# A change to a kernel

A Trainium2 kernel in Tile. Each change is traced through the code before it is run; then its result is given, and at the end why.

## The inputs

From the reference program:

~~~python
D_MODEL = 1024
BATCH = 1
SEQ = 512
DEPTH = 2
N_EVEN = (DEPTH + 1) // 2
N_ODD = DEPTH // 2
MIX_WIDTH = 1024
A_GROUPS = 4
A_GROUP_DIM = 128
A_WIDTH = A_GROUPS * A_GROUP_DIM
CHUNK = 128
SGU_LN_EPS = 1e-5
B_HEADS = 8
B_HEAD_DIM = 64
B_WIDTH = B_HEADS * B_HEAD_DIM
DECAY_LORA = 64
ICLR_LORA = 64
GATE_LORA = 128
B_IN = 3 * B_WIDTH + DECAY_LORA + ICLR_LORA + GATE_LORA
RWKV_GN_EPS = 64e-5
IN0 = 2 * A_WIDTH + B_IN
C_HEADS = 8
C_KV_HEADS = 2
C_GROUP = C_HEADS // C_KV_HEADS
C_HEAD_DIM = 64
C_WIDTH = C_HEADS * C_HEAD_DIM
KV_WIDTH = C_KV_HEADS * C_HEAD_DIM
N_BRANCH = 3
CMP_LEN = 32
CMP_STRIDE = 16
CMP_HIDDEN = 256
SLC_BLK = 64
SEL_TOPK = 8
WIN = 512
QBLK = 128
ROT_DIM = C_HEAD_DIM // 4
ROPE_THETA = 500000.0
D_WIDTH = 512
CONV_W = 3
IN1 = C_WIDTH + 6 * KV_WIDTH + C_HEADS * N_BRANCH + 3 * D_WIDTH
FFN_DIM = 2816
N_EXPERTS = 8
TOP_K = 2
EXPERT_DIM = 1408
MOE_BLK = 256
NORM_EPS = 1e-6
NEG_INF = -1e30
FORCE_BONUS = 1e6
~~~

The reference program's inputs, by name, type and shape:

~~~text
x: float32 [1, 512, 1024]
e_norm_mix: float32 [1, 1024]
e_w_in: float32 [1, 1024, 2816]
sgu_ln_g: float32 [1, 512]
sgu_ln_b: float32 [1, 512]
sgu_w: float32 [1, 4, 128, 128]
sgu_b: float32 [1, 4, 128]
rwkv_mu: float32 [1, 1792]
rwkv_w0: float32 [1, 512]
rwkv_w2: float32 [1, 64, 512]
rwkv_a0: float32 [1, 512]
rwkv_a2: float32 [1, 64, 512]
rwkv_g2: float32 [1, 128, 512]
rwkv_k_k: float32 [1, 512]
rwkv_k_a: float32 [1, 512]
rwkv_r_k: float32 [1, 8, 64]
rwkv_gn_g: float32 [1, 512]
rwkv_gn_b: float32 [1, 512]
e_w_out: float32 [1, 1024, 1024]
e_norm_ffn: float32 [1, 1024]
ffn_w_gate: float32 [1, 1024, 2816]
ffn_w_up: float32 [1, 1024, 2816]
ffn_w_down: float32 [1, 2816, 1024]
o_norm_mix: float32 [1, 1024]
o_w_in: float32 [1, 1024, 2840]
nsa_cmp_pos_k: float32 [1, 32, 64]
nsa_cmp_pos_v: float32 [1, 32, 64]
nsa_cmp_k_w1: float32 [1, 2048, 256]
nsa_cmp_k_w2: float32 [1, 256, 64]
nsa_cmp_v_w1: float32 [1, 2048, 256]
nsa_cmp_v_w2: float32 [1, 256, 64]
conv_w: float32 [1, 3, 512]
o_w_out: float32 [1, 1024, 1024]
o_norm_ffn: float32 [1, 1024]
moe_router: float32 [1, 1024, 8]
moe_router_b: float32 [1, 8]
moe_w_gate: float32 [1, 8, 1024, 1408]
moe_w_up: float32 [1, 8, 1024, 1408]
moe_w_down: float32 [1, 8, 1408, 1024]
final_norm: float32 [1024]
~~~

## The kernel

This version passes the check below. Parts that the changes do not touch are left out, as marked.

~~~python
import math
from contextlib import ExitStack
import numpy as np
import concourse.bass as bass
import concourse.tile as tile
from concourse import mybir
F32 = mybir.dt.float32
F32R = mybir.dt.float32r
BF16 = mybir.dt.bfloat16
I32 = mybir.dt.int32
AF = mybir.ActivationFunctionType
ALU = mybir.AluOpType
# ... lines 13 to 15 left out
D = 1024
NTB = 4
# ... lines 18 to 20 left out
WBUFS = 3
# ... lines 22 to 47 left out
        self.tiles = tiles
# ... lines 49 to 51 left out
class Body:
    def __init__(self, ctx, tc, I, out):
        self.ctx, self.tc, self.nc, self.I, self.out = ctx, tc, tc.nc, I, out
# ... lines 55 to 57 left out
        self.wp = pool("weights", WBUFS)
        self.wi, self.wj, self.wx_bufs, self.wx_pairs, self.wx, self.xw = 0, 0, 0, 0, None, None
        self.sm = pool("small", 4)
# ... lines 61 to 63 left out
        for tb in range(NTB):
# ... lines 65 to 77 left out
        self.junk = self.cp.tile([128, D], BF16, name="junk")
        self.eps = self.cp.tile([128, 1], F32, name="eps")
        nc.gpsimd.memset(self.eps, 1e-6)
        self.warm = self.cp.tile([128, 1], F32, name="warm")
# ... lines 82 to 85 left out
    def psum(self):
        return self.pm.tile([128, 512], F32, name="pmm")
# ... lines 88 to 90 left out
    def unit(self, dram, sub=None, with_raw=False, room=None, raw=None):
# ... lines 92 to 96 left out
        wp, bufs = (self.wp, WBUFS) if self.wj % (WBUFS + self.wx_pairs) < WBUFS else (self.wx, self.wx_pairs)
        self.wj += 1
        hi = wp.tile([128, 1024], F32R, name="whi", bufs=bufs)
# ... lines 100 to 104 left out
        mm = self.nc.tensor.matmul
        mm(ps, lh, rh, start=start, stop=False)
        mm(ps, lh, rl, start=False, stop=False)
        mm(ps, ll, rh, start=False, stop=stop)
    def extra_weights(self, ctx, raws, pairs):
        self.wi, self.wj, self.wx_bufs, self.wx_pairs = 0, 0, raws, pairs
        self.wx = ctx.enter_context(self.tc.tile_pool(name="weights_x", bufs=raws))
# ... lines 112 to 114 left out
    def square_half(self, tb, nh):
        ss = self.sm.tile([128, 1], F32, name="ss")
# ... lines 117 to 119 left out
    def mean_half(self, tb):
        ss, pre = self.square_half(tb, 0), self.sm.tile([128, 1], F32, name="pre")
        self.nc.vector.tensor_scalar(pre, ss, 1.0 / D, 1e-6, op0=ALU.mult, op1=ALU.add)
        return pre
    def root(self, tb, pre):
        rs = self.square_half(tb, 1)
        self.nc.scalar.activation(rs, rs, AF.Sqrt, bias=pre, scale=1.0 / D)
# ... lines 127 to 132 left out
    def norm_steps(self, grow, room):
# ... lines 134 to 144 left out
        def step(tb, nh):
# ... lines 146 to 148 left out
            rs = self.root(tb, pre[tb])
# ... lines 150 to 170 left out
        ps = self.psum()
# ... lines 172 to 175 left out
    def out_rows(self, w, act, after=None, room=None, ahead=None):
# ... lines 177 to 180 left out
        for tb in range(NTB):
# ... lines 182 to 190 left out
    def out_last(self, w, act, wd, actd):
        nc = self.nc
        halves = [[], []]
# ... lines 194 to 207 left out
        for tb in range(NTB):
# ... lines 209 to 233 left out
    def layer0_mix(self):
        nc, tc, I = self.nc, self.tc, self.I
        with ExitStack() as ctx:
# ... lines 237 to 266 left out
            def out(pb):
                ready = sorted(ya)
                after = None
                if pb == 3:
                    after = self.norm_steps(self.gain_row("e_norm_ffn", wk, tag="kza"), [
                        (wk, dict(tag="gna")), (wk, dict(tag="gka")), (wk, dict(tag="gna")), (self.wp, dict(tag="wraw"))])
# ... lines 273 to 279 left out
    def rwkv_consts(self, cp):
        nc, I = self.nc, self.I
        def load(name, shape, src):
# ... lines 283 to 285 left out
        self.w2a2 = load("w2a2", [128, 512], I["rwkv_w2a2"])
        self.g2 = load("g2", [128, 512], I["rwkv_g2"])
        self.bones = load("bones", [128, 128], I["bones"])
        self.id64 = load("id64", [128, 64], I["id64"])
        self.gmask = load("gmask", [128, 128], I["gmask"])
        self.lmask = load("lmask", [128, 6, 64], I["lmask"])
        nmu = COLS["rwkv_mu"]
        self.omu = cp.tile([128, 14], F32, name="omu")
        nc.vector.tensor_scalar(self.omu, self.cols[:, nmu:nmu + 14], -1.0, 1.0, op0=ALU.mult, op1=ALU.add)
        self.oka = cp.tile([128, 4], F32, name="oka")
        nc.vector.tensor_scalar(self.oka, self.col("rwkv_k_a", 0, 4), -1.0, 1.0, op0=ALU.mult, op1=ALU.add)
# ... lines 297 to 301 left out
        self.ltri = load("ltri", [128, 128], I["tri"])
# ... lines 303 to 306 left out
    def shift(self, ps, j, dst):
        nc = self.nc
        nc.scalar.activation(dst, ps, AF.Copy, scale=self.omu[:, j:j + 1])
        nc.vector.scalar_tensor_tensor(dst[:, 1:T], ps[:, 0:T - 1], self.col("rwkv_mu", j), dst[:, 1:T],
                                       op0=ALU.mult, op1=ALU.add)
    def inv_norm(self, tag, ps, sq, root):
        nc = self.nc
        n = self.sm.tile([128, 8], F32, tag="nrm" + tag, name="nrm", bufs=1)
        for tb in range(NTB):
# ... lines 316 to 318 left out
        nc.vector.reciprocal(n, n)
        nc.vector.tensor_copy(sq.rearrange("p (n j) -> p n j", n=8), n.unsqueeze(2).broadcast_to([128, 8, 64]))
        for tb in range(NTB):
# ... lines 322 to 324 left out
    def rwkv_front(self, wk, pb, rkv, wal):
        nc = self.nc
        V, S, G, mm = nc.vector, nc.scalar, nc.gpsimd, nc.tensor.matmul
# ... lines 328 to 331 left out
        ps = self.prf.tile([128, 512], F32, name="prf")
        mm(ps, self.w2a2[64:128, fs], wal[64:128, :], start=True, stop=True)
        sg = w("sg", (128, 8, 65))
        G.memset(sg[:, :, 0:1], 0.0)
        S.activation(sg[:, :, 1:65], c8(ps), AF.Tanh, bias=self.hwa[:, pb:pb + 1], scale=0.5)
        V.tensor_scalar(sg[:, :, 1:65], sg[:, :, 1:65], 1.0, None, op0=ALU.add)
        cs = w("cs", (128, 8, 65))
        V.tensor_tensor_scan(cs.rearrange("p c s -> p (c s)"), self.msk65.rearrange("p c s -> p (c s)"),
                             sg.rearrange("p c s -> p (c s)"), 0.0, op0=ALU.mult, op1=ALU.add)
        rp = sg[:, :, 1:65]
        S.activation(rp, cs[:, :, 1:65], AF.Exp, scale=0.5 * CDEC)
        P = cs
        S.activation(P, cs, AF.Exp, scale=-0.5 * CDEC)
        Pp, Pc = P[:, :, 0:64], P[:, :, 1:65]
        PC = P[:, :, 64:65].broadcast_to([128, 8, 64])
        ps = self.prf.tile([128, 512], F32, name="prf")
        mm(ps, self.w2a2[0:64, fs], wal[0:64, :], start=True, stop=True)
        a = w("a")
        S.activation(a, ps, AF.Tanh, bias=self.hwa[:, 4 + pb:5 + pb], scale=0.5)
        V.tensor_scalar(a, a, 0.5, 0.5, op0=ALU.mult, op1=ALU.add)
        sq = w("tA")
        S.activation(sq, k, AF.Square, scale=self.col("rwkv_k_k", pb))
        ps = self.prf.tile([128, 512], F32, name="prf")
        pn = self.inv_norm("f", ps, sq, lambda o, i: (S.activation(o, i, AF.Sqrt),
# ... lines 356 to 359 left out
        V.tensor_scalar(ka, a, self.col("rwkv_k_a", pb), self.oka[:, pb:pb + 1], op0=ALU.mult, op1=ALU.add)
# ... lines 361 to 370 left out
        G.tensor_mul(c8(nb2), c8(nb), PC)
        dP = w("dP", (128, 8, 64), bufs=2)
        idb = self.id64.unsqueeze(1).broadcast_to([128, 8, 64])
        G.tensor_tensor(dP, idb, PC, op=ALU.mult)
# ... lines 375 to 377 left out
        G.tensor_mul(c8(k2), c8(kh), PC)
        ps = self.prf.tile([128, 512], F32, name="prf")
        mm(ps, self.bones, bo, start=True, stop=True)
# ... lines 381 to 383 left out
    def rwkv_late(self, wk, pb, fr, gl):
        nc = self.nc
        V, S, G, mm = nc.vector, nc.scalar, nc.gpsimd, nc.tensor.matmul
# ... lines 387 to 414 left out
        for name, src in (("kt", flat(kr[:, 0])), ("nbt", nb2), ("k2t", k2), ("vt", v)):
            ps = rbank()
            turn(ps, src)
            if name == "kt":
                S.activation(kz[:, :, 0, :], c8(ps), AF.Copy)
            else:
                tm[name] = c8(alloc(name))
                S.activation(tm[name], c8(ps), AF.Copy)
# ... lines 423 to 425 left out
        for name, src in (("gn", nb), ("gk", kh)):
# ... lines 427 to 429 left out
            for i, ps in enumerate(pss):
# ... lines 431 to 438 left out
        for i, ps in enumerate(pss):
            S.activation(NB[:, i * 4:i * 4 + 4], quart(ps), AF.Copy)
        Y = c8(alloc("Y"))
        V.tensor_tensor(Y, NT, lm(0), op=ALU.mult)
        V.tensor_add(Y, Y, idb)
        for l in range(1, 6):
# ... lines 445 to 447 left out
            S.activation(X, c8(ps), AF.Copy)
            Nl = c8(alloc("NTl"))
            G.tensor_tensor(Nl, NB, lm(l), op=ALU.mult)
            pss = products(2, lambda x: (x.par, x.et), lambda x: Nl[x.pe, x.hn, :], lambda x: X[x.pe, x.dx, :])
            Tt = c8(alloc("Tt"))
            for i, ps in enumerate(pss):
                V.tensor_tensor(Tt[:, i * 4:i * 4 + 4], quart(ps), idb[:, 0:4], op=ALU.add)
            ps, = products(1, lambda x: (x.par, x.dq), lambda x: Tt[x.tok, x.et, :], lambda x: Y[x.tok, x.dq, :])
            S.activation(Y, c8(ps), AF.Copy)
        ps, = products(1, lambda x: (x.par, x.j), lambda x: BT[x.tok, x.dq, :], lambda x: vt[x.tok, x.j, :])
        S.activation(kz[:, :, 1, :], c8(ps), AF.Copy)
# ... lines 459 to 471 left out
        for i, ps in enumerate(pss):
# ... lines 473 to 475 left out
        for i, ps in enumerate(pss):
            V.tensor_add(odd(RT, i), quart(ps), odd(RT, i))
        def sums(terms):
            pss = [rbank() for _ in range(2)]
            for x in cells:
                o = pss[x.par][half(x.hh), (x.c // 2) * 64:(x.c // 2 + 1) * 64]
                for i, (lhs, rhs) in enumerate(terms):
# ... lines 483 to 487 left out
        for i, ps in enumerate(pss):
            S.activation(odd(H, i), quart(ps), AF.Copy)
# ... lines 490 to 497 left out
        ps = rbank()
# ... lines 499 to 504 left out
        S.activation(y[:, 64:512], ps[:, 64:512], AF.Copy)
        pss = sums(((lambda x: Z[x.tok, x.j, :], lambda x: AbT[x.tok, x.dq, :]),
                    (lambda x: vt[x.tok, x.j, :], lambda x: AkT[x.tok, x.dq, :])))
        for i, ps in enumerate(pss):
            V.tensor_add(odd(c8(y), i), quart(ps), odd(c8(y), i))
        ps = rbank()
        mm(ps, self.bones, y, start=True, stop=True)
        yc = alloc("Tt")
        V.scalar_tensor_tensor(yc, ps, -1.0 / 64, y, op0=ALU.mult, op1=ALU.add)
        S.activation(y, yc, AF.Square)
        ps = rbank()
        pn = self.inv_norm("ab"[pb % 2], ps, y, lambda o, i: S.activation(o, i, AF.Sqrt, bias=self.gneps, scale=1.0 / 64))
        V.scalar_tensor_tensor(yc, yc, self.col("rwkv_gn_g", pb), pn, op0=ALU.mult, op1=ALU.mult)
        V.scalar_tensor_tensor(yc, yc, self.col("rwkv_gn_b", pb), bon, op0=ALU.add, op1=ALU.add)
        ps = rbank()
# ... lines 520 to 522 left out
    def sgu(self, wk, g):
        nc, I = self.nc, self.I
        V, S, G, mm = nc.vector, nc.scalar, nc.gpsimd, nc.tensor.matmul
# ... lines 526 to 531 left out
        G.tensor_tensor(sw, sw, ltri, op=ALU.mult)
# ... lines 533 to 535 left out
        ps = self.psum()
        for tb in range(NTB):
            t = slice(tb * 128, (tb + 1) * 128)
            nc.tensor.transpose(ps[:, t], gv[:, t], self.ident)
        mv = self.sm.tile([128, 4, 2], F32, name="mv", bufs=1)
        for tb in range(NTB):
            st = self.sm.tile([128, 6], F32, name="st", bufs=2)
            V.bn_stats(st, ps[:, tb * 128:(tb + 1) * 128])
            V.bn_aggr(mv[:, tb, :], st)
        sd = self.sm.tile([128, 4], F32, name="sd", bufs=1)
        S.activation(sd, mv[:, :, 1], AF.Sqrt, bias=epsl)
        V.reciprocal(sd, sd)
        vn = wk.tile([128, 4, 128], F32, name="sg")
        for tb in range(NTB):
# ... lines 550 to 552 left out
        V.tensor_tensor(vn, vn, ln[:, 1, :].unsqueeze(1).broadcast_to([128, 4, 128]), op=ALU.add)
# ... lines 554 to 556 left out
        ps = self.psum()
# ... lines 558 to 561 left out
        V.tensor_tensor(c4(gv), c4(ps), ln[:, 2, :].unsqueeze(1).broadcast_to([128, 4, 128]), op=ALU.add)
        V.tensor_mul(gu, gu, gv)
        return self.split_tiles(wk, gu, "ya")
    def ffn(self):
        nc, tc, I = self.nc, self.tc, self.I
        with ExitStack() as ctx:
# ... lines 568 to 571 left out
            for f in range(22):
# ... lines 573 to 585 left out
                acts.append((ah, al))
# ... lines 587 to 595 left out
            for nh in range(2):
                n = slice(nh * 512, (nh + 1) * 512)
                ps = [pd.tile([128, 512], F32, name="pd") for _ in range(NTB)]
                if nh == 1:
                    step = self.norm_steps(self.gain_row("o_norm_mix", wk, bufs=1), [
                        (self.wx, dict(tag="wraw")), (self.wx, dict(tag="wraw")), (self.wx, dict(tag="wraw")),
                        (self.wp, dict(tag="wraw"))])
# ... lines 603 to 615 left out
    def layer1_mix(self):
        nc, tc, I = self.nc, self.tc, self.I
        with ExitStack() as ctx:
# ... lines 619 to 626 left out
            self.grow = self.cp1.tile([128, D], F32, tag="klox", name="grow")
            nc.sync.dma_start(self.grow, I["o_norm_ffn"].broadcast_to([128, D]))
            yd = [self.conv(b) for b in range(3)]
            self.out_rows(I["w_out1a"][0:2], yd[0:2])
            yd.append(self.conv(3))
            yc = []
            for q in range(4):
# ... lines 634 to 636 left out
                yc.append((hi, lo))
            self.out_last(I["w_out1"], yc, I["w_out1a"][2:4], yd[2:4])
    def bank(self, tag, bufs):
        return self.pa.tile([128, 512], F32, name="pa_" + tag, bufs=bufs)
    def nsa_consts(self):
        nc, I, cp = self.nc, self.I, self.cp1
        def load(name, shape, src):
# ... lines 644 to 647 left out
        for i in range(2):
            t = self.wk1.tile([128, T], F32, tag="prob", name="rope", bufs=4)
            nc.sync.dma_start(t, I["rope"][:, i, :])
            self.rope.append(t)
        self.rot = load("rot", [128, 128], I["rot"])
        self.dmask = load("dmask", [128, 512], I["dmask"])
        self.cpos = load("cpos", [128, 2, 16], I["cmp_pos"])
        self.cw2 = load("cw2", [128, 2, 2, 64], I["cmp_w2"])
        self.cmask = load("cmask", [128, 4, 32], I["cmask"])
        self.bmask = load("bmask", [128, 4], I["bmask"])
    def roped(self, ps, q):
        V, S, G = self.nc.vector, self.nc.scalar, self.nc.gpsimd
        S.activation(q, ps, AF.Copy)
        pr = self.bank("sc", 2)
        self.nc.tensor.matmul(pr, self.rot, q, start=True, stop=True)
        dst = self.wk1.tile([128, T], F32, tag="pt", name="roped", bufs=PTB)
        V.tensor_tensor(dst, pr, self.rope[1], op=ALU.mult)
        t = self.wk1.tile([128, T], F32, tag="wB", name="qcos")
        G.tensor_tensor(t, q, self.rope[0], op=ALU.mult)
        V.tensor_add(dst, dst, t)
        return dst
    def stacked(self, src, lo, name):
        nc, cp = self.nc, self.cp1
        out = []
        for g in range(2):
            p = slice(g * 64, g * 64 + 64)
            t = cp.tile([128, T], F32R, name=name + "ab"[g])
            nc.scalar.activation(t[p], src[p], AF.Copy)
            nc.vector.tensor_sub(lo[g][p], src[p], t[p].bitcast(F32))
            out.append(t)
        return out
    def nsa_proj(self):
        nc, I, cp, wk = self.nc, self.I, self.cp1, self.wk1
        V, S, G = nc.vector, nc.scalar, nc.gpsimd
# ... lines 682 to 684 left out
        pss = self.proj_first([self.ahead[0], self.unit(I["w_in1"][1], G, raw=self.ahead[1])], lambda: self.bank("sc", 2))
        other = cp.tile([128, 2, T], F32R, tag="klox", name="klox")
        for i in range(2):
# ... lines 688 to 693 left out
            self.kk.append(kk)
            self.klo.append(lo)
        self.qs, self.qq = [], []
        for b in range(4):
# ... lines 698 to 703 left out
            self.qs.append(q)
            self.qq.append(qq)
# ... lines 706 to 708 left out
        for tb in range(NTB):
            t = slice(tb * 128, (tb + 1) * 128)
            ps = self.psum()
# ... lines 712 to 719 left out
        for j in range(2):
            ps = self.proj_block(unit(9 + j))
            raw = wk.tile([128, T], F32, tag="wA", name="craw")
            S.activation(raw, ps, AF.Copy)
            z = cp.tile([128, 16, 2, 32], F32, name="zc%d" % j)
            G.memset(z[:, :, :, 31:32], 0.0)
            for g in range(2):
# ... lines 727 to 731 left out
                for lh in range(2):
                    V.tensor_tensor(z[:, lh * 8:lh * 8 + 8, g, 0:31], zv[:, :, lh:lh + 31],
                                    self.cpos[:, j, lh * 8:lh * 8 + 8].unsqueeze(2).broadcast_to([128, 8, 31]),
                                    op=ALU.add)
            self.zc.append(z)
    def attend(self, tb):
        nc, wk = self.nc, self.wk1
        V, S, G, mm = nc.vector, nc.scalar, nc.gpsimd, nc.tensor.matmul
# ... lines 740 to 742 left out
        po = self.bank("po", 1)
        for br in range(2):
            sm = self.sm.tile([128, 8], F32, name="smm", bufs=2)
            mn = self.sm.tile([128, 8], F32, name="mn", bufs=2)
            pt = [[wk.tile([128, 2, 4, 128], F32, name="pt", bufs=PTB) for _ in range((tb + 2) // 2)] for _ in range(2)]
            for b in range(4):
                es = []
                for g in range(2):
                    i = b * 2 + g
                    ps = self.bank("sc", 2)
# ... lines 753 to 755 left out
                    V.tensor_tensor_reduce(e[:, 0:n], ps[:, 0:n], self.dmask[:, 512 - n:512], scale=-0.125,
                                           scalar=3e38, op0=ALU.add, op1=ALU.min, accum_out=mn[:, i:i + 1])
                    S.activation(e[:, 0:n], e[:, 0:n], AF.Exp, bias=mn[:, i:i + 1], scale=-1.0,
                                 accum_out=sm[:, i:i + 1])
                    es.append(e)
                rc = sm[:, b * 2:b * 2 + 2]
                V.tensor_scalar(rc, rc, 1e-30, None, op0=ALU.max)
                V.reciprocal(rc, rc)
                for g in range(2):
# ... lines 765 to 767 left out
                    ps = self.bank("tr", 2)
# ... lines 769 to 771 left out
                    for j, d in enumerate(pt[g]):
                        m = min(2, tb + 1 - 2 * j)
                        S.activation(d[:, 0:m, b, :], ps[:, j * 256:j * 256 + m * 128].rearrange("p (k t) -> p k t", k=m),
                                     AF.Copy)
# ... lines 776 to 781 left out
        for i in range(2):
            S.activation(self.acc[i][:, :, t], po[:, i * 256:i * 256 + 256].rearrange("p (b t) -> p b t", b=2), AF.Copy)
    def compress(self):
        nc, I, cp, wk = self.nc, self.I, self.cp1, self.wk1
        V, S, G, mm = nc.vector, nc.scalar, nc.gpsimd, nc.tensor.matmul
        self.kbd = cp.tile([128, 2, 32], F32, name="kbd")
        G.memset(self.kbd, 0.0)
        self.vbd = cp.tile([128, 2, 4, 64], F32, name="vbd")
        for j in range(2):
            ps = self.psum()
# ... lines 792 to 799 left out
            ps = self.psum()
# ... lines 801 to 804 left out
            for g in range(2):
                ps = self.psum()
# ... lines 807 to 811 left out
                else:
                    h4 = wk.tile([128, 2, 4, 32], F32, name="h4")
                    for hb in range(2):
                        G.tensor_copy(h4[:, hb], hid[:, hb, g, :].unsqueeze(1).broadcast_to([128, 4, 32]))
# ... lines 816 to 819 left out
    def attend_cmp(self, tb, po):
        nc, wk = self.nc, self.wk1
        V, S, mm = nc.vector, nc.scalar, nc.tensor.matmul
        t = slice(tb * 128, (tb + 1) * 128)
        ps = self.bank("sc", 2)
# ... lines 825 to 835 left out
        V.tensor_scalar(neg, cm, 1e30, -1e30, op0=ALU.mult, op1=ALU.add)
        V.tensor_tensor(s, s, neg.unsqueeze(1).broadcast_to([128, 8, 32]), op=ALU.add)
        m = self.sm.tile([128, 8], F32, name="cm", bufs=2)
        V.tensor_reduce(m, s, op=ALU.max, axis=AX.X)
        V.tensor_tensor(s, s, m.unsqueeze(2).broadcast_to([128, 8, 32]), op=ALU.subtract)
        S.activation(s, s, AF.Exp)
        V.tensor_tensor(s, s, mk, op=ALU.mult)
        V.tensor_reduce(m, s, op=ALU.add, axis=AX.X)
        V.tensor_scalar(m, m, 1e-30, None, op0=ALU.max)
        V.reciprocal(m, m)
        V.tensor_tensor(m, m, self.gat[:, tb, :, 0], op=ALU.mult)
        V.tensor_tensor(s, s, m.unsqueeze(2).broadcast_to([128, 8, 32]), op=ALU.mult)
        ps = self.bank("tr", 2)
# ... lines 849 to 857 left out
    def conv(self, b):
        nc, I, cp, wk = self.nc, self.I, self.cp1, self.wk1
        V, S, G = nc.vector, nc.scalar, nc.gpsimd
        z = wk.tile([128, T + 2], F32, tag="wA", name="cz")
        G.memset(z[:, 0:2], 0.0)
        pc = self.proj_block(self.unit(I["w_in1"][11 + 3 * b]))
        S.activation(z[:, 2:T + 2], pc, AF.Copy)
# ... lines 865 to 868 left out
        for i in (1, 2):
            V.scalar_tensor_tensor(y, z[:, i:i + T], self.col("conv_w", 4 * i + b), y, op0=ALU.mult, op1=ALU.add)
# ... lines 871 to 873 left out
    def raw_unit(self, dram, hold=None):
        i = self.wi % (WBUFS + self.wx_bufs + (XRAWS if self.xw else 0))
        self.wi += 1
        wp, bufs = ((self.wp, WBUFS) if i < WBUFS else (self.wx, self.wx_bufs) if i < WBUFS + self.wx_bufs
                    else (self.xw, XRAWS))
        raw = wp.tile([128, 1024], F32, name="wraw", bufs=bufs)
# ... lines 880 to 884 left out
    def moe_consts(self, cp):
        nc, I = self.nc, self.I
        self.slot0 = cp.tile([128, 1, 2], I32, name="slot0")
        self.slot = cp.tile([128, 7, 2], I32, name="slot")
        self.row = cp.tile([128, 2, NTB], I32, name="row")
        self.gates = cp.tile([128, NTB], F32, name="gates")
# ... lines 891 to 897 left out
        def load(name, shape, src):
# ... lines 899 to 901 left out
        wr = load("wr", [128, KB, 8], I["w_router"])
        gcol = load("gcol", [128, KB], I["ffn_gain"])
# ... lines 904 to 906 left out
        self.fold = load("fold", [128, 8], I["fold"])
        self.br = load("br", [128, 8], I["b_router"].broadcast_to([128, 8]))
        stri = load("stri", [128, 128], I["stri"])
        self.tie = load("tie", [128, 8, 8], I["tie"])
        self.ebase = load("ebase", [128, 8], I["ebase"])
        self.slots = load("slots", [128, CAP], I["slots"])
        tid = load("tid", [128, NTB], I["tid"])
# ... lines 914 to 921 left out
    def moe(self):
        nc, tc, I = self.nc, self.tc, self.I
        with ExitStack() as ctx:
# ... lines 925 to 928 left out
            bank = lambda: py.tile([128, 512], F32, name="pe")
            self.experts(wk, bank, self.route(rp, bank))
    def router(self, tb, pre):
        nc, V, S, mm = self.nc, self.nc.vector, self.nc.scalar, self.nc.tensor.matmul
        h = self.h[:, tb, :]
        xt = [self.wk1.tile([128, 4, 128], F32, tag="wA", name="xt") for _ in range(2)]
        def turn(half):
            ps = self.bank("tr", 2)
# ... lines 937 to 939 left out
            S.activation(xt[half], ps.rearrange("p (q t) -> p q t", q=4), AF.Copy)
        turn(0)
        rs = self.root(tb, pre)
        x = self.wp.tile([128, D], F32, tag="wraw", name="xs")
        if tb < NTB - 1:
            V.scalar_tensor_tensor(x, h, rs, self.grow, op0=ALU.mult, op1=ALU.mult)
        else:
            for n in (slice(0, 512), slice(512, 1024)):
                nc.gpsimd.tensor_mul(x[:, n], h[:, n], self.grow[:, n])
            V.tensor_scalar(x, x, rs, None, op0=ALU.mult)
# ... lines 950 to 953 left out
        ps = self.bank("tr", 2)
# ... lines 955 to 963 left out
        V.scalar_tensor_tensor(lg, ps[:, 128:136], rs, self.br, op0=ALU.mult, op1=ALU.add)
# ... lines 965 to 967 left out
        V.tensor_tensor(gt, a, b, op=ALU.is_gt)
        V.tensor_tensor(eq, a, b, op=ALU.is_equal)
        V.tensor_tensor(eq, eq, self.tie, op=ALU.mult)
        V.tensor_add(gt, gt, eq)
        V.tensor_reduce(self.rank[:, tb, :], gt, op=ALU.add, axis=AX.X)
        V.tensor_scalar(self.sel[:, tb, :], self.rank[:, tb, :], 2.0, None, op0=ALU.is_lt)
        yield 1
        if tb == 0:
            self.pos = self.bank("po", 1)
# ... lines 977 to 982 left out
        V.scalar_tensor_tensor(key, pos, 1.0, fit, op0=ALU.add, op1=ALU.mult)
        V.tensor_scalar(self.oh0[:, tb, :], self.slots, self.key[:, tb, 0:1], None, op0=ALU.is_equal)
        V.scalar_tensor_tensor(self.rowf[:, tb, :], pos, float(CAP - 1), self.ebase, op0=ALU.min, op1=ALU.add)
        if tb == NTB - 1:
            yield 1
            pi = self.bank("sc", 2)
            self.slot_dots(pi, self.oh0, 0)
            self.slot_rows(pi, self.slot0, 0, 1)
            ps = self.bank("sc", 2)
# ... lines 992 to 999 left out
    def route(self, rp, bank):
        nc, I = self.nc, self.I
        V, S, G, mm = nc.vector, nc.scalar, nc.gpsimd, nc.tensor.matmul
        def new(name, *shape, dtype=F32):
            return rp.tile([128] + list(shape), dtype, name=name)
        slots, identb, lg, rank, sel, fit, key, row, cnt = (
            self.slots, self.identb, self.lg, self.rank, self.sel, self.fit, self.key, self.rowf, self.cnt)
        b4 = [128, NTB, 8]
        pi = bank()
# ... lines 1009 to 1015 left out
        self.pick = []
        zero = new("zero", CAP - 128, dtype=BF16)
        G.memset(zero, 0.0)
        for i in range(3):
            ps = bank()
# ... lines 1021 to 1028 left out
            p = rp.tile([128, T], F32R, name="pick%d" % i)
            S.activation(p, ps, AF.Copy)
            self.pick.append(p)
        m, ex, gate = new("rmx", NTB), new("rex", NTB, 8), new("gate", NTB, 8)
        V.tensor_reduce(m, lg, op=ALU.max, axis=AX.X)
        V.tensor_tensor(ex, lg, m.unsqueeze(2).broadcast_to(b4), op=ALU.subtract)
        S.activation(ex, ex, AF.Exp)
        V.tensor_mul(ex, ex, sel)
        V.tensor_reduce(m, ex, op=ALU.add, axis=AX.X)
        V.reciprocal(m, m)
        V.tensor_tensor(gate, ex, m.unsqueeze(2).broadcast_to(b4), op=ALU.mult)
        gin, tmp, mc, idx = new("gin", NTB, 8), new("tmp", NTB, 8), new("mc", NTB, 8), new("idx", 2, NTB)
        V.tensor_mul(gin, gate, fit)
        for tb in range(NTB):
            nc.sync.dma_start(self.gd[tb * 128:(tb + 1) * 128, :], gin[:, tb, :])
        V.scalar_tensor_tensor(row, row, float(-7 * CAP), fit, op0=ALU.add, op1=ALU.mult)
        for c in range(2):
            V.tensor_scalar(mc, rank, float(c), None, op0=ALU.is_equal)
            V.tensor_mul(tmp, mc, row)
            V.tensor_reduce(idx[:, c, :], tmp[:, :, 0:7], op=ALU.add, axis=AX.X)
        V.tensor_scalar(idx, idx, float(7 * CAP), None, op0=ALU.add)
        V.tensor_copy(self.gates, gin[:, :, 7])
# ... lines 1051 to 1054 left out
    def slot_rows(self, pi, slot, e0, e1):
        for i, n in ((0, 128), (1, CAP - 128)):
            v = pi[0:n, 0:16].rearrange("p (e i) -> p e i", e=8)[:, e0:e1, i]
            self.nc.vector.tensor_scalar(slot[0:n, :, i], v, 256.0, None, op0=ALU.add)
    def experts(self, wk, bank, route):
        nc, tc, I = self.nc, self.tc, self.I
        V, S, G, mm = nc.vector, nc.scalar, nc.gpsimd, nc.tensor.matmul
        if True:
            rest = slice(0, CAP - 128)
            st = {}
            def fetch(e):
                x = wk.tile([128, 2, D], F32, name="xm")
# ... lines 1067 to 1070 left out
                st["m", e] = x
            def load(e):
                x = st["m", e]
                xg = wk.tile([128, KB, 2, 128], F32R, name="xg", bufs=2)
                xr = wk.tile([128, KB, CAP - 128], F32, name="xr", bufs=2)
                for k0 in (0, 4):
                    ps = bank()
# ... lines 1078 to 1080 left out
                    S.activation(xg[:, k0:k0 + 4, 0, :], src, AF.Copy)
                    V.tensor_sub(xg[:, k0:k0 + 4, 1, :], src, xg[:, k0:k0 + 4, 0, :].bitcast(F32))
                ps = bank()
                for kb in range(KB):
                    nc.tensor.transpose(ps[:, kb * 32:kb * 32 + 32], x[rest, 1, kb * 128:(kb + 1) * 128], self.ident[rest, rest])
                S.activation(xr, ps[:, 0:KB * 32].rearrange("p (k s) -> p k s", k=KB), AF.Copy)
                st["x", e] = xg, xr
# ... lines 1088 to 1092 left out
            for e in range(8):
                for g in range(3):
                    src = I["moe_gu"][e * 2 + g] if g < 2 else I["moe_gv"][e]
                    plan.append([src[k] for k in range(KB)])
                plan.append([I["moe_dn"][e * 11 + f] for f in range(11)])
            queue = [(i, k) for i, units in enumerate(plan) for k in range(len(units))]
            room = [WBUFS + 5 + XRAWS]
            def top_up():
                while queue and room[0]:
                    i, k = queue.pop(0)
                    raws[i, k] = self.raw_unit(plan[i][k], st["m", 0][:, 0, 0:1] if (i, k) <= (1, KB) else None)
                    room[0] -= 1
            def halves(i, k):
# ... lines 1106 to 1108 left out
            def rows(i, xs, wide, tail, rest_turn, rest_tail, mid=None, after=None):
                e, (x, xr), n = i // 4, xs, len(plan[i])
                py, pr = [bank() for _ in range(2)], self.psum()
                def main(k, nhs=(0, 1)):
                    w = halves(i, k)
                    for nh in nhs:
                        for j, (ia, iw) in enumerate(terms):
                            mm(py[nh][:, 0:wide], x[:, k, ia, :], w[iw][:, nh * wide:(nh + 1) * wide],
                               start=(k + j == 0), stop=(k == n - 1 and j == 2))
                def others(ks):
                    for k in ks:
                        for nh in range(2):
                            q = k % 2 * 64 + nh * 32
                            mm(pr[q:q + 32, 0:wide], xr[:, k, :], raws[i, k][:, nh * wide:(nh + 1) * wide],
                               start=(k < 2), stop=(k + 2 >= n))
                def before(k):
                    main(k)
                    if 0 < e and k + 3 < n:
                        halves(i, k + 3)
                    if k == 3:
                        while later:
                            later.pop(0)()
                    if k == 4 and mid:
                        mid()
                    if i in (29, 30) and k in (1, 5):
                        combine((i - 29) * 2 + k // 4)
                last = i == len(plan) - 1
# ... lines 1136 to 1149 stand in the diff
                elif i > 2:
                    for k in range(3):
                        halves(i + 1, k)
                tail(py)
                if 0 < e and not last:
                    with tc.If(self.load[e] > 128):
                        rest_turn()
                        others(range(n))
                        rest_tail(pr)
                else:
                    if not last:
                        rest_turn()
                        others(range(n))
                        rest_tail(pr)
                room[0] += n
                top_up()
                for p in range((n + 1) // 2):
                    if after:
                        after(p)
# ... lines 1169 to 1176 stand in the diff
                    nf, fs = wide // 128, slice(g * 4, g * 4 + wide // 128)
                    ar = wk.tile([128, 128], F32, name="ar", bufs=2)
                    def tail(py, wide=wide, nf=nf, fs=fs):
                        a = wk.tile([128, 512], F32, name="gu")
                        S.activation(a[:, 0:wide], py[0][:, 0:wide], AF.Silu)
                        V.tensor_mul(a[:, 0:wide], a[:, 0:wide], py[1][:, 0:wide])
                        def turn():
                            ps = bank()
                            for f in range(nf):
                                nc.tensor.transpose(ps[:, f * 128:(f + 1) * 128], a[:, f * 128:(f + 1) * 128], self.ident)
                            src = ps[:, 0:nf * 128].rearrange("p (f s) -> p f s", f=nf)
                            S.activation(act[:, fs, 0, :], src, AF.Copy)
                            V.tensor_sub(act[:, fs, 1, :], src, act[:, fs, 0, :].bitcast(F32))
                        later.append(turn)
                    def rest_tail(pr, ar=ar, wide=wide, nf=nf):
                        t, r = (wk.tile([64, 512], F32, name=n) for n in ("part", "rest"))
                        n = slice(0, wide)
                        S.activation(t[:, n], pr[odd, n], AF.Copy)
                        V.tensor_add(r[:, n], pr[small, n], t[:, n])
                        S.activation(t[32:64, n], r[0:32, n], AF.Silu)
                        for f in range(nf):
                            c = slice(f * 128, (f + 1) * 128)
                            V.tensor_mul(ar[f * 32:f * 32 + 32, :], r[32:64, c], t[32:64, c])
                    def rest_turn(ar=ar, nf=nf, fs=fs):
                        pq = self.psum()
                        nc.tensor.transpose(pq[:, 0:nf * 32], ar[0:nf * 32, :], self.ident[0:nf * 32, 0:nf * 32])
                        S.activation(actr[:, fs, :], pq[:, 0:nf * 32].rearrange("p (f s) -> p f s", f=nf), AF.Copy)
                    rows(e * 4 + g, st["x", e], wide, tail, turned[-1], rest_tail, None,
                         (lambda p: gather(p)) if (e, g) == (7, 0) else None)
                    turned.append(rest_turn)
                st["a", e] = act, actr
                st["t", e] = turned[-1]
            def down(e):
                y = wk.tile([128, D], F32R if e == 7 else F32, name="y")
                if e < 7:
                    fetch_gates(e)
                def tail(py):
                    for nh in range(2):
                        S.activation(y[:, nh * 512:(nh + 1) * 512], py[nh], AF.Copy,
                                     **({} if e == 7 else dict(scale=st["g", e][:, 0, e:e + 1])))
                    if e < 7:
                        G.dma_start(self.yd[e * CAP:e * CAP + 128, :], y)
                    else:
                        yl = wk.tile([128, D], F32R, tag="xm", name="yl")
# ... lines 1221 to 1227 stand in the diff
                    S.activation(t, pr[odd, :], AF.Copy)
                    if e < 7:
                        V.tensor_add(t, pr[small, :], t)
                        V.tensor_scalar(yr[small, :], t, st["g", e][small, 1, e:e + 1], None, op0=ALU.mult)
                        for nh in range(2):
                            G.dma_start(self.yd[e * CAP + 128:(e + 1) * CAP, nh * 512:(nh + 1) * 512],
                                        yr[nh * 32:nh * 32 + 32, :])
                    else:
# ... lines 1236 to 1242 stand in the diff
                g = self.sm.tile([128, 2, 8], F32, name="gslot", bufs=2)
                at = lambda i, n: self.slot[0:n, e - 1, i:i + 1] if e else self.slot0[0:n, 0, i:i + 1]
                for i, to, n in ((0, slice(0, 128), 128), (1, slice(0, 32), 32), (1, slice(32, 64), 32)):
                    nc.gpsimd.indirect_dma_start(
                        out=g[to, i, :], out_offset=None, in_=self.gd,
                        in_offset=bass.IndirectOffsetOnAxis(ap=at(i, n), axis=0))
                st["g", e] = g
            def gather(step):
                j, tb = divmod(step, NTB)
                yg = wk.tile([128, D], F32, tag="yg%d" % tb, name="yg")
                nc.gpsimd.indirect_dma_start(
                    out=yg, out_offset=None, in_=self.yd,
                    in_offset=bass.IndirectOffsetOnAxis(ap=self.row[:, j, tb:tb + 1], axis=0))
                st["yg", step] = yg
            def combine(step):
                tb = step % NTB
# ... lines 1259 to 1273 stand in the diff
            fetch(0)
            for k in range(WBUFS, KB):
                raws[0, k] = self.raw_unit(plan[0][k], st["m", 0][:, 0, 0:1])
            load(0)
            next(route)
            top_up()
            later.append(lambda: list(route))
            order = ExitStack()
            for e in range(8):
                if e < 7:
                    fetch(e + 1)
                if e == 1:
                    order.enter_context(tc.manual_schedule(engines=fixed))
                    self.load = nc.values_load_multi_w_load_instructions(self.cnti[0:1, 0:9], min_val=0, max_val=T)[1]
                gate_up(e)
                if e == 0:
                    none = wk.tile([128, D], F32, tag="y", name="none")
                    G.memset(none[rest, :], 0.0)
                    for i in range(1, 7):
                        G.dma_start(self.yd[i * CAP + 128:(i + 1) * CAP, :], none[rest, :])
# ... lines 1294 to 1324 stand in the diff
        self.xw = None
        with tc.If(self.load[8] > LIM):
            self.xh, self.xl = (Blocks([self.xraw.tile([128, 2, T], F32R, tag="wraw", name="ox" + i, bufs=XRAWS)
                                        for _ in range(4)]) for i in "hl")
            for tb in range(NTB):
                t = slice(tb * 128, (tb + 1) * 128)
                x = wk.tile([128, D], F32, tag="yg0", name="ox")
                nc.sync.dma_start(x, self.xd[t, :])
                for half in range(2):
                    ps = self.psum()
                    for q in range(4):
                        kb = half * 4 + q
                        nc.tensor.transpose(ps[:, q * 128:(q + 1) * 128], x[:, kb * 128:(kb + 1) * 128], self.ident)
                    for i in range(2):
                        src = ps[:, i * 256:(i + 1) * 256].rearrange("p (q t) -> p q t", q=2)
                        hi, lo = (x.tiles[half * 2 + i][:, :, t] for x in (self.xh, self.xl))
                        self.split(hi, lo, src)
            for e in range(8):
                with tc.If(self.load[e] > LIM):
                    parts = [wk.tile([128, 6, T], F32, tag="act", name="oact", bufs=2) for _ in range(2)]
                    act = [parts[f // 6][:, f % 6, :] for f in range(11)]
                    for f in range(11):
                        src, wide = (I["moe_gu"][e * 2 + f // 4], 512) if f < 8 else (I["moe_gv"][e], 384)
                        cols = lambda i: src[:, :, i + f % 4 * 128:i + f % 4 * 128 + 128].rearrange("k p c -> p k c")
                        pg = self.proj_block(self.unit(cols(0)))
                        S.activation(act[f], pg, AF.Silu)
                        pu = self.proj_block(self.unit(cols(wide)))
                        V.tensor_mul(act[f], act[f], pu)
                    for d in range(KB):
                        ws = [wk.tile([128, 8, 128], F32, tag="yg%d" % j, name="ow") for j in range(2)]
                        w = [ws[f // 8][:, f % 8, :] for f in range(11)]
                        for f in range(11):
                            nc.sync.dma_start(w[f], I["moe_dn"][e * 11 + f][:, d * 128:(d + 1) * 128])
                        ps = self.psum()
                        for tb in range(NTB):
                            t = slice(tb * 128, (tb + 1) * 128)
                            for f in range(11):
                                mm(ps[:, t], act[f][:, t], w[f], start=(f == 0), stop=(f == 10))
                        for tb in range(NTB):
# ... lines 1364 to 1369 stand in the diff
        b.layer0_mix()
        b.ffn()
        with tc.tile_pool(name="m_const", bufs=1) as cp:
            dp = ctx.enter_context(tc.tile_pool(name="m_dram", bufs=1, space=bass.MemoryType.DRAM))
            b.xd = dp.tile([T, D], F32, name="xd")
            b.yd = dp.tile([7 * CAP + 32, D], F32, name="yd")
            b.gd = dp.tile([T, 8], F32, name="gd")
            b.moe_consts(cp)
            b.layer1_mix()
            b.xctx.close()
# ... lines 1380 to 1386 left out
def layout(inp):
# ... lines 1388 to 1401 left out
    st = (s[:, None] < s[None]).astype(np.float32)
    se = (s[:, None] <= s[None]).astype(np.float32)
    A["gmask"] = np.tile(np.concatenate([st, se], 1), (2, 1))
# ... lines 1405 to 1485 left out
def kernel(**inputs):
# ... lines 1487 to 1490 left out
    I = {k: nc.dram_tensor(k, v.shape, F32, kind="ExternalInput").ap() for k, v in arrays.items()}
    out = nc.dram_tensor("out", (T, D), F32, kind="ExternalOutput").ap()
# ... lines 1493 to 1495 left out
    return r.results[0]["out"].reshape(1, T, D)
~~~

## The check

Each version is built for the chip and then run in the instruction-level simulator with its race detector on. The run must end, and the outputs must be finite and agree with the reference within bounds. A version can fail by a data race, a semaphore race, a deadlock, NaN or inf, wrong values, a read of memory that it has not written, or a refusal by the build. The simulator fills memory that was never written with NaN and refuses most reads of bytes that still belong to an earlier tile. Tile gives a tile its slot at its first write; tiles of one tag take their slots in the order in which the code first writes them, while other ready work may be reordered; a deadlock over slots is found when the kernel is built.

## Change 1, to the kernel above

~~~diff
--- before.py
+++ after.py
@@ -1136,14 +1136,14 @@
                 for k in range(8 if last else n):
                     before(k)
                 if last:
-                    rest_turn()
-                    others(range(8))
                     for k in range(8, n):
                         halves(i, k)
                     for step in range(NTB, 2 * NTB):
                         combine(step)
-                    others(range(8, n))
-                    rest_tail(pr)
+                    with tc.If(self.load[e] > 128):
+                        rest_turn()
+                        others(range(n))
+                        rest_tail(pr)
                     for nh in range(2):
                         for k in range(8, n):
                             main(k, (nh,))
@@ -1169,8 +1169,6 @@
             def gate_up(e):
                 act = wk.tile([128, 11, 2, 128], F32R, name="act", bufs=2)
                 actr = wk.tile([128, 11, CAP - 128], F32, name="actr", bufs=2)
-                if e == 7:
-                    G.memset(actr, 0.0)
                 turned = [lambda: None]
                 for g in range(3):
                     wide = 512 if g < 2 else 384
@@ -1221,7 +1219,7 @@
                         for nh in range(2):
                             n = slice(nh * 512, (nh + 1) * 512)
                             V.tensor_sub(yl[:, n], py[nh], y[:, n].bitcast(F32))
-                        st["y"][0:0] = [y, yl]
+                        st["y"] = y, yl
                 def rest_tail(pr):
                     yr = wk.tile([128, 512], F32R if e == 7 else F32, tag="rest", name="yr")
                     t = wk.tile([64, 512], F32, name="part")
@@ -1236,7 +1234,11 @@
                         V.tensor_add(t, pr[small, :], t)
                         S.activation(yr[small, :], t, AF.Copy)
                         V.tensor_sub(yr[odd, :], t, yr[small, :].bitcast(F32))
-                        st["y"] = [yr]
+                        for tb in range(NTB):
+                            for nh in range(2):
+                                ps = bank()
+                                mm(ps, self.pick[1 + nh][:, tb * 128:(tb + 1) * 128], yr, start=True, stop=True)
+                                gated(tb, nh, ps)
                 rows(e * 4 + 3, st["a", e], 512, tail, st["t", e], rest_tail, (lambda: load(e + 1)) if e < 7 else None,
                      None)
             def fetch_gates(e):
@@ -1259,15 +1261,16 @@
                 V.tensor_add(self.h[:, tb, :], self.h[:, tb, :], st["yg", step])
                 if step < NTB:
                     gather(step + NTB)
+            def gated(tb, nh, ps):
+                n = slice(nh * 512, (nh + 1) * 512)
+                V.scalar_tensor_tensor(self.h[:, tb, n], ps, self.gates[:, tb:tb + 1], self.h[:, tb, n],
+                                       op0=ALU.mult, op1=ALU.add)
             def combine_last(tb, nh):
                 n, t = slice(nh * 512, (nh + 1) * 512), slice(tb * 128, (tb + 1) * 128)
                 ps = bank()
-                y, yl, yr = st["y"]
-                mm(ps, self.pick[0][:, t], y[:, n], start=True, stop=False)
-                mm(ps, self.pick[0][:, t], yl[:, n], start=False, stop=False)
-                mm(ps, self.pick[1 + nh][:, t], yr, start=False, stop=True)
-                V.scalar_tensor_tensor(self.h[:, tb, n], ps, self.gates[:, tb:tb + 1], self.h[:, tb, n],
-                                       op0=ALU.mult, op1=ALU.add)
+                for j, y in enumerate(st["y"]):
+                    mm(ps, self.pick[0][:, t], y[:, n], start=(j == 0), stop=(j == 1))
+                gated(tb, nh, ps)
             queue, room[0] = queue[KB:], room[0] - KB
             for k in range(WBUFS):
                 raws[0, k] = self.raw_unit(plan[0][k], self.slot0[:, 0, 0:1] if k else None)
@@ -1294,31 +1297,30 @@
                     G.dma_start(self.yd[7 * CAP:, :], none[rest, :])
                 down(e)
             order.close()
-            self.overflow(wk)
-            S.activation(self.warm, self.eps, AF.Sqrt)
             self.fgain = wk.tile([128, D], F32, tag="xg", name="fgain", bufs=2)
             nc.sync.dma_start(self.fgain, I["final_norm"].broadcast_to([128, D]))
-            ss = wk.tile([128, NTB, 2], F32, name="fss")
-            outs = []
-            for nh in range(2):
-                n = slice(nh * 512, (nh + 1) * 512)
-                for tb in range(NTB):
-                    combine_last(tb, nh)
-                    h = self.h[:, tb, n]
-                    S.activation(self.junk[:, 0:512], h, AF.Square, accum_out=ss[:, tb, nh:nh + 1])
-                    if nh == 0:
-                        V.tensor_scalar(ss[:, tb, 0:1], ss[:, tb, 0:1], 1.0 / D, 1e-6, op0=ALU.mult, op1=ALU.add)
-                        o = self.wp.tile([128, D], F32, tag=("wraw", "whi")[tb % 2], name="fo")
-                        G.tensor_mul(o[:, n], h, self.fgain[:, n])
-                        outs.append(o)
-                    else:
-                        o = outs[tb]
-                        rs = self.sm.tile([128, 1], F32, name="rs")
-                        S.activation(rs, ss[:, tb, 1:2], AF.Sqrt, bias=ss[:, tb, 0:1], scale=1.0 / D)
-                        V.reciprocal(rs, rs)
-                        S.activation(o[:, 0:512], o[:, 0:512], AF.Copy, scale=rs)
-                        V.scalar_tensor_tensor(o[:, n], h, rs, self.fgain[:, n], op0=ALU.mult, op1=ALU.mult)
-                        nc.sync.dma_start(self.out[tb * 128:(tb + 1) * 128, :], o)
+            for tb in range(NTB):
+                self.final(wk, tb, combine_last)
+            self.overflow(wk)
+    def final(self, wk, tb, combine=None):
+        nc, V, S, G = self.nc, self.nc.vector, self.nc.scalar, self.nc.gpsimd
+        ss, rs = self.sm.tile([128, 2], F32, name="fss"), self.sm.tile([128, 1], F32, name="rs")
+        o = wk.tile([128, D], F32, tag="yg%d" % tb, name="fo")
+        halves = [slice(nh * 512, (nh + 1) * 512) for nh in range(2)]
+        for nh, n in enumerate(halves):
+            if combine:
+                combine(tb, nh)
+            h = self.h[:, tb, n]
+            S.activation(self.junk[:, 0:512], h, AF.Square, accum_out=ss[:, nh:nh + 1])
+            if nh == 0:
+                V.tensor_scalar(ss[:, 0:1], ss[:, 0:1], 1.0 / D, 1e-6, op0=ALU.mult, op1=ALU.add)
+                G.tensor_mul(o[:, n], h, self.fgain[:, n])
+        S.activation(rs, ss[:, 1:2], AF.Sqrt, bias=ss[:, 0:1], scale=1.0 / D)
+        V.reciprocal(rs, rs)
+        S.activation(o[:, halves[0]], o[:, halves[0]], AF.Copy, scale=rs)
+        V.scalar_tensor_tensor(o[:, halves[1]], self.h[:, tb, halves[1]], rs, self.fgain[:, halves[1]], op0=ALU.mult,
+                               op1=ALU.mult)
+        nc.sync.dma_start(self.out[tb * 128:(tb + 1) * 128, :], o)
     def overflow(self, wk):
         nc, tc, I = self.nc, self.tc, self.I
         V, S, mm = nc.vector, nc.scalar, nc.tensor.matmul
@@ -1364,6 +1366,8 @@
                             hs = self.h[:, tb, d * 128:(d + 1) * 128]
                             V.scalar_tensor_tensor(hs, ps[:, tb * 128:(tb + 1) * 128], self.over[:, tb, e:e + 1], hs,
                                                    op0=ALU.mult, op1=ALU.add)
+            for tb in range(NTB):
+                self.final(wk, tb)
 def build(tc, I, out):
     with ExitStack() as ctx:
         b = Body(ctx, tc, I, out)
~~~

### Trace

1. The hunks, in order.
- H1, `rows`, last unit (i = 31, e = 7, n = 11): `rest_turn()`, `others`, `rest_tail(pr)` move under `tc.If(self.load[e] > 128)`, after `combine(4..7)`. Touches `pr`, `pq`, `actr`, `raws[31, k]`.
- H2, `gate_up`: removes `G.memset(actr, 0.0)` for e = 7.
- H3, `down.tail`: `st["y"] = y, yl`.
- H4, `down.rest_tail`, e = 7: 8 matmuls `pick[1 + nh]` × `yr` into `bank()` tiles (tag `pe`), each followed by `gated`, inside the new If.
- H5: `gated` split out; `combine_last` keeps two matmuls.
- H6: final norm becomes `final`, per tb; `o` moves from `self.wp` (`wraw`/`whi`) to `wk` tag `yg%d`; `ss` moves to `self.sm`; the `warm` Sqrt goes; `overflow` runs after the first store of `self.out`.
- H7: a second `final(wk, tb)` inside `tc.If(self.load[8] > LIM)`, a second writer of `self.out`.

2. H2: who writes `actr` before it is read? `rest_turn` writes `actr[:, fs, :]` with fs = 0:4, 4:8, 8:11. For e = 7, `turned[-1]` is the empty lambda at g = 0, so the turn of g = 0 runs in the If of i = 29, that of g = 1 in the If of i = 30, and that of g = 2 (`st["t", 7]`) in the new If of i = 31. The only printed reader is `xr[:, k, :]` in `others(range(11))`, after `rest_turn()` in that same If. All carry the condition `self.load[7] > 128`. Taken: columns 0..10 are written first. Not taken: nothing is read. Experts 1 to 6 show the same order by the lines `rest_turn(); others(range(n)); rest_tail(pr)`. The memset covered the unconditional read that H1 removes.

3. H1: `ar` of g = 2 is written by `rest_tail` in the If of i = 30 and is now read only under the same condition. Before the change it was read unconditionally. The read set only shrinks here.

4. H1: accumulation in `pr`. q = k%2·64 + nh·32: k = 0 starts quadrants 0 and 32, k = 1 starts 64 and 96 (`start=(k < 2)`), k = 5 adds at 64 and 96, k = 9 and k = 10 stop (`k + 2 >= 11`). One start per quadrant. The Trainium skill, "PSUM — Partial Sum Buffer", states that groups in different quadrants of one bank are independent and that a start clears only the bank holding its output. `py[0]`, `py[1]` are open groups across the If (k = 0..7 before, 8..10 after), in other tiles than `pr`, so their bits are untouched.

5. H1: `raws[31, 0..10]` must all be live at the If. For down units of e = 1..6 `others(range(n))` reads all 11 after the mains, and `room[0] += n` follows it. The budget `WBUFS + 5 + XRAWS` is therefore sized for 11 live raws, and the queue is empty at i = 31.

6. H1: `halves(i, 8..10)` are traced before the If and consumed by `main(k, (nh,))` after it. That is three hi/lo pairs held across the If. The `i > 2` branch holds `halves(i + 1, 0..2)` across the If of every earlier unit, also three, against `WBUFS = 3`. No `halves` call stands inside the If, so it asks for no further pair.

7. H4: slots of tag `pe` inside the new If. Live across it: `py[0]` and `py[1]`, first written at k = 0, last read in `tail(py)` after the If. Inside: eight `bank()` tiles, each written by one matmul and read by one `gated`, so each is released before the next but one is needed. Is a third slot there? The If cannot interleave with outside work, so with bufs = 2 the first matmul would wait for `tail`, a deadlock at build. Evidence in printed lines: `before(3)` pops `later`, whose `turn` calls `bank()` while both `py` are open; `before(4)` calls `load(e + 1)`, which takes three `bank()` tiles with both `py` open. The passing code thus needs at least three slots. With three, the eight tiles go through the one free slot in turn. Has that slot been released on entry? Its last user is `turn` at k = 3, read by `S.activation` and `V.tensor_sub` into `act`, with no dependence on anything after the If. The pool's `bufs` line is left out. The cycle does not form on the printed lines.

8. H4: `pq` and `pr` from `self.psum()`: `pq` written and copied out, then `pr` written, both within the If, as `rest_turn` precedes `others`. `yr` (tag `rest`) and `t` (tag `part`) are written and read inside the If only. `yr[small]` and `yr[odd]` fill the 128 partitions the matmul contracts over; the definition of `odd` is left out, and `rest_tail` reads `pr[odd, :]` into a 64-partition `t`. Operands: `pick` F32R, `yr` F32R, output [128, 512] fp32, one bank. `gated` has one PSUM input, `ps`; the other tensor is SBUF `h`.

9. H3 to H5: values. Before: h += gate·(pick0·y + pick0·yl + pick[1+nh]·yr). After: h += gate·pick[1+nh]·yr when load[7] > 128, then h += gate·(pick0·y + pick0·yl). When load[7] ≤ 128 no token holds slots 128 and up, so that term selected nothing. `start=(j == 0), stop=(j == 1)` opens and closes the group. `combine(4..7)` precede the If in trace order, and all `h` updates are VectorE adds on a tracked tile.

10. H6: tag `yg%d` for `o`. `gather(tb)` and `gather(tb + 4)` tiles are last read by `combine`, all before `final`. `o` has the same [128, D] F32 shape, so no growth. For tb = 0: `o[:, 0:512]` written by GpSimd from SBUF `h` and `fgain`, rescaled by ScalarE, `o[:, 512:1024]` by VectorE, then stored whole. `ss[:, 0]` becomes sum/D + eps and is the bias for Sqrt of `ss[:, 1]`/D; both columns are written by `accum_out` first. `fss` adds four small slots to `sm`; `rs` had 4 slots and four users.

11. H6, `fgain` on tag `xg`, bufs 2: `xg` of e = 6 and 7 are released after `gate_up(7)`. It now lives through `overflow`, whose tags include `wraw`, `yg0`, `yg1`, `act`; none is `xg`.

12. H6/H7: the first `final` leaves `h` holding expert 7's share and only reads it afterwards. In `overflow`, `x` takes `yg0` after the store of `o` completes, which depends on nothing in the If. Overflow adds into `h`, then `final(wk, tb)` with `combine=None` recomputes and stores again. Two DMAs write `self.out[tb*128:...]`. The Trainium skill, "DMA: Bandwidth & Descriptors", warns that a shared queue does not order two DMAs. What orders them: the second `o` has tag `yg%d` and Tile tracks write-after-write from access history; the If is scheduled as a discrete unit after the first stores. The second store exists at run time only if load[8] > LIM, and `LIM` is left out.

13. The removed `warm` activation preloaded a table; it carried no data dependence, since `final` does not read `self.warm`.

14. Weighing. No fault is certain. Possible ones, by order met: a build deadlock over `pe` slots inside the new If (step 7), closed by the `bank()` calls in `before(3)` and `before(4)`; a race between the two stores to `self.out` (step 12), reachable only on overflow. The riskiest new access is `ps = bank()` under the If with both `py` open; `later.pop(0)()` at k = 3 shows the third slot. The forecast is a pass.

Verdict before the run: it passes the check (chance of passing: 70 in 100).

### Result

The version deadlocked.

~~~text
DeadlockException: Deadlock detected!
Tile pe_14447 (needed by I-14415, BassTileConditionalBlock from kernel.py::1143) is waiting for a slot of tag 'pe' (without tag= or offset=, a tile's tag is its name) of pool 'e_psum' (bufs=5); only 2 of that tag's slots are held (by pe_14322, pe_14323), but this control-flow block can't start until as many are free as its body uses.
If the tiles on a line above must be live at the same time, raise bufs= for their tag or give some of them another tag.
  line 1497, in kernel: with tile.TileContext(nc) as tc:
~~~

## Trying a fix

The message names tag `pe` of pool `e_psum`, `bufs=5`. `pe_14322` and `pe_14323` hold two slots; they are very likely `py[0]` and `py[1]`, written by `before(k)` and last read in `tail(py)`, after the new If. Three slots are free. The If body is scheduled whole, so its slots must be free before it starts; H4 makes 4 × 2 = 8 `bank()` tiles in it, more than three even if capped at five. The If waits for `tail`, and `tail` for the If. The line `ps = bank()` inside H4's loops set this off; step 7 wrongly let the tiles rotate through one slot. The body must use at most three tiles. Sharing two tiles keeps H1's placement ahead of the last mains; moving the If behind `tail(py)` would give that up. No other printed If has `py` open across it.

~~~diff
--- before.py
+++ after.py
@@ -1235,9 +1235,9 @@
                         S.activation(yr[small, :], t, AF.Copy)
                         V.tensor_sub(yr[odd, :], t, yr[small, :].bitcast(F32))
+                        pss = [bank() for _ in range(2)]
                         for tb in range(NTB):
                             for nh in range(2):
-                                ps = bank()
-                                mm(ps, self.pick[1 + nh][:, tb * 128:(tb + 1) * 128], yr, start=True, stop=True)
-                                gated(tb, nh, ps)
+                                mm(pss[nh], self.pick[1 + nh][:, tb * 128:(tb + 1) * 128], yr, start=True, stop=True)
+                                gated(tb, nh, pss[nh])
                 rows(e * 4 + 3, st["a", e], 512, tail, st["t", e], rest_tail, (lambda: load(e + 1)) if e < 7 else None,
                      None)
~~~

Two shared tiles plus `py[0]` and `py[1]` make four of five `pe` slots, so the If can start. Each later matmul into a shared tile waits for the `gated` read of the one before, a tracked dependence, and `start=True` overwrites the whole bank. The `pmm` demand of `pq` and `pr` matches earlier Ifs. The remaining risk is a fault the deadlock hid, in the second `final` or in the left-out pool sizes, so a pass is likely, not certain. Chance of passing: 83 in 100.

The patched version passed the check.

The run confirms that a body with two `pe` tiles can start while both `py` are open; the patched version was not run on a chip. The patch cures the fault for the check and keeps H1's placement. It gives up a rotation over more banks: each shared tile serves four `tb` in turn, and its next matmul waits for `gated`. H7 went untested if the overflow branch was not taken. The printed code shows no other place to mend.

## Why change 1 failed

The deciding rule comes from the message: a control-flow block claims the slots of its whole body before it starts, so its tiles cannot take turns in fewer free ones. The claim cannot exceed the tag's `bufs`: the printed `overflow` body, part of a version that builds, makes more `self.psum()` tiles than PSUM has banks, so tiles may take turns inside a block once the slots it claims are free. The kernel before the change was protected because its printed `bank()` calls with both `py` open stand outside any If, where a freed slot serves the next tile, while the If bodies take their PSUM tiles from `self.psum()`.

On a chip. The build stops while the instructions are being ordered, so no program exists and nothing reaches a chip.

The trace in hindsight. Step 7 found the place and closed it wrongly: "With three, the eight tiles go through the one free slot in turn." Its evidence, `before(3)` and `before(4)`, stands outside any If and proves only that a third slot exists; even three free slots did not suffice. The step had noted that the If "cannot interleave with outside work" but never counted the body's demand against the free slots. The printed code showed that no earlier If in `rows` calls `bank()`, and PSUM's 8 banks, shared with `pmm`, cannot give `pe` 2 + 8 slots. Step 14 repeated the false closure. Step 6's "No `halves` call stands inside the If" holds. Step 11's list of the overflow's tags leaves out `yg2` and `yg3`, which H7's `final` takes; its conclusion on `xg` holds. The second suspicion, two stores to `self.out`, stands unchanged in the patched version; whether the overflow branch ran is not shown.

To carry over. When a change allocates tiles of a tag inside a `tc.If` while other tiles of that tag stay live across the block, count the slots that the whole body uses, at most `bufs`, against `bufs` minus the held ones. Rotation of that tag outside an If is no evidence for rotation inside one.
